# A change to a kernel

A Trainium2 kernel in raw Bass. Each change is traced through the code before it is run; then its result is given, and at the end why.

## The inputs

From the reference program:

~~~python
D_MODEL = 1024
BATCH = 1
SEQ = 256
DEPTH = 2
GRID_W = 64
CTX_LEN = 256
HEAD_DIM = 64
NORM_EPS = 1e-6
POOL_WIDTH = D_MODEL // 4
POOL_WINDOWS = (2, 4, 8, 16)
POOL_GROUP = POOL_WIDTH // 4
GLA_WIDTH = D_MODEL // 4
GLA_DK = 64
GLA_DV = 64
GLA_HEADS = GLA_WIDTH // GLA_DV
GLA_GATE_RANK = 16
GLA_GATE_NORM = 16.0
GLA_CHUNK = 64
ATTN_WIDTH = D_MODEL // 2
ATTN_Q_HEADS = ATTN_WIDTH // HEAD_DIM
ATTN_KV_HEADS = ATTN_Q_HEADS // 4
ATTN_KV_WIDTH = ATTN_KV_HEADS * HEAD_DIM
Q_BLOCK = 128
ROPE_THETA = 10000.0
MLP_HIDDEN = 4 * D_MODEL
IN_SIZES = (POOL_WIDTH,
            GLA_HEADS * GLA_DK, GLA_HEADS * GLA_DK,
            GLA_WIDTH, GLA_WIDTH,
            GLA_GATE_RANK, GLA_GATE_RANK,
            ATTN_WIDTH, ATTN_KV_WIDTH, ATTN_KV_WIDTH)
IN_WIDTH = sum(IN_SIZES)
MIX_WIDTH = POOL_WIDTH + GLA_WIDTH + ATTN_WIDTH
FOX_HEADS = 4
FOX_HEAD_DIM = 64
MOBA_HEADS = 4
MOBA_HEAD_DIM = 64
MOBA_BLOCK = 256
MOBA_TOPK = 3
MOBA_Q_CHUNK = 32
MLA_HEADS = 8
def setup_inputs(seed=0):
    out = dict(first_inputs(seed))
    for name, value in second_inputs(seed + 1).items():
        if name != "x":
            out[name + "_2"] = value
    return out
def setup_inputs(seed=0):
    import zlib
    import numpy as np
    out = dict(_drawn_inputs(seed))
    spreads = {}
    factors = {'g_mix': 3.351,
     's_pool': 3.046,
     'b_gate': 8.0,
     'g_gla': 8.0,
     'g_q': 8.0,
     'g_k': 8.0,
     'g_q_lat_2': 4.394}
    for name, (base, spread) in spreads.items():
        noise = np.random.default_rng([zlib.crc32(name.encode()), seed]).standard_normal(out[name].shape)
        drawn = base * np.exp(spread * noise) if base else spread * noise
        out[name] = __import__('jax').numpy.asarray(drawn.astype(out[name].dtype))
    for name, factor in factors.items():
        out[name] = (out[name] * factor).astype(out[name].dtype)
    return out
~~~

## The kernel

This version passes the check below. Parts that the changes do not touch are left out, as marked.

~~~python
import math
import numpy as np
import concourse.bass as bass
from concourse import mybir
from contextlib import ExitStack
D = 1024
P = 128
KT = D // P
L = 2
S = 256
TS = S // P
MODC = 512
# ... lines 13 to 16 left out
EPS = 1e-6
# ... lines 18 to 27 left out
CONST = [("ident", 128), ("up16", 128), ("lo16", 128), ("after16", 128), ("before16", 128), ("up", 128),
# ... lines 29 to 53 left out
def vectors(i):
    return 2 if i == 0 else 1
BESIDE1 = [16, 12]
def loads():
    out, mods = MODS[:NFIRST - 1] + [("in1", 0, 0)] + MODS[NFIRST - 1:NFIRST], MODS[NFIRST:]
    def take(m):
        got = mods[:m]
        del mods[:m]
        return got
# ... lines 63 to 70 stand in the diff
    for l in range(L):
        ins = [("in2", l, c) for c in range(len(CH2))]
        out += [("par2a", l, 0)] + take(1) + ins[:3] + [("par2b", l, 0)] + take(1) + ins[3:] + take(2)
        out += [("out2", l, h) for h in range(2)]
        out += [("up2", l, c) for c in range(F2 // 256)]
        out += [("down2", l, c) for c in range(2 * len(HC2))]
    assert not mods
    return out
LOADS = loads()
PLACE = {key: i for i, key in enumerate(key for key in LOADS if key[0][:3] != "par")}
# ... lines 81 to 88 left out
def in1_jobs(l):
    out = []
    for c, (c0, c1) in enumerate(CH1):
        for t in range(4):
            lo, hi = 0, c1 - c0
            if l == L - 1 and t >= 2 and c not in (0, 2):
                continue
            out.append((c, t, lo, hi, "va"[len(out) % 2]))
    return out
def jobs_until(l, c):
    return sum(job[0] < c for job in in1_jobs(l))
# ... lines 100 to 105 stand in the diff
    out = []
    for p, pair in enumerate(pairs1(l)):
        if pair[2] == 0:
            out += [[(p, 0)], [(p, 1)]]
        elif p % 2 == 0:
            out += [[(p, 0), (p + 1, 0)], [(p, 1), (p + 1, 1)]]
    return out
def placed(l, p, e):
# ... lines 114 to 121 stand in the diff
AHEAD = 4
STATES = [((2, 3), (3, 2)), ((3, 0), (2, 1)), ((0, 1), (1, 0))]
SCALE2 = {"fox": 1.0, "moba": 0.125, "mla": 96.0 ** -0.5}
def counter():
    seen = {}
    def nth(sem, k=1):
        seen[sem.name] = seen.get(sem.name, 0) + k
        return seen[sem.name]
    return nth
def trunks(nc, a, out):
# ... lines 132 to 137 left out
    with ctx:
# ... lines 139 to 145 left out
        arena = sb("arena", [P, ARENA])
# ... lines 147 to 151 left out
        GA = sb("GA", [P, 2, D])
# ... lines 153 to 164 left out
        la = GA[:, :, :].rearrange("p a (b n) -> p (a b) n", b=2)
# ... lines 166 to 178 left out
        def const(name):
            at, n = cons_at[name]
            return cons[:, at:at + n]
        ident = const("ident")
        ones = const("ones")
# ... lines 184 to 201 left out
        def mixer_views(l):
            own = SPLITS.index(("out1", l, 1)) % 2
# ... lines 204 to 209 left out
        def features(t):
            at = (AQ, AQ + 256) if t % 2 == 0 else (GK, GQ)
            both, rest_ = u[:, :, at[0]:at[0] + 256], u[:, :, at[1]:at[1] + 256]
            return both, both[:, :, 0:P], both[:, :, P:2 * P], rest_[:, :, 0:P], rest_[:, :, P:2 * P]
        qT = actT[:, 0:4, :]
        kT = actT[:, 4:6, :]
# ... lines 216 to 259 left out
        names = """cons_in slot_read par_in ga_in m_filled t5_stored t5_in out_stored
            v_filled v_emptied a_filled a_emptied s_filled s_emptied g_filled g_emptied v_step a_step
            gla_ready ms_ready rstd_ready pool_ready cexp_ready cT_ready sums_ready modT_ready
            x_in gf_in x_ready sq_ready xn_ready zlog_ready la_ready exps_in exps_out qk_ready
            ke_ready AT_ready gexp_ready aq_ready nm_ready mixt_ready hid_ready hsq_ready whi_ready w_ready acth_ready act_ready actp_ready
            fneg_ready flog_ready lf_ready qa_ready lat_ready heads_ready p2_ready sg_ready mixh_ready late_in half_ready gsq_ready p_filled p_emptied rinv_ready high_ready spread_ready""".split()
        (cons_in, slot_read, par_in, ga_in, m_filled, t5_stored, t5_in, out_stored,
         v_filled, v_emptied, a_filled, a_emptied, s_filled, s_emptied, g_filled, g_emptied, v_step, a_step,
         gla_ready, ms_ready, rstd_ready, pool_ready, cexp_ready, cT_ready, sums_ready, modT_ready,
         x_in, gf_in, x_ready, sq_ready, xn_ready, zlog_ready, la_ready, exps_in, exps_out, qk_ready,
# ... lines 270 to 289 left out
        def upper(key):
            if key[0] == "out1" and key[2] == 0:
# ... lines 292 to 305 left out
        def par1(name):
# ... lines 307 to 319 left out
        t5rows = la
        gf = params[:, 1024:2048]
        mark = {}
# ... lines 323 to 325 left out
        def updates(kind, l):
            if kind == "par1":
                return sum(2 * len(tiles1(i)) for i in range(l))
            return updates("par1", L) + TS + 2 * TS * l
        block = ctx.enter_context(nc.Block())
        @block.sync
        def _(sp):
# ... lines 333 to 335 left out
            for key in LOADS:
                kind, l, c = key
                if kind == "par1":
                    if l > 0:
                        sp.wait_ge(x_ready, updates(kind, l))
                    sp.dma_start(params[:, 0:p1n], a["par1"][l]).then_inc(par_in, 16)
# ... lines 342 to 372 left out
                elif kind in ("out1", "out2"):
                    w = a["w_out"] if kind == "out1" else a["w_out_2"]
# ... lines 375 to 388 left out
                elif kind == "down2":
                    half, (k0, k1) = c // 3, HC2[c % 3]
                    src = a["w_down_2"][l, k0 * P:k1 * P, half * MODC:(half + 1) * MODC]
                    sp.dma_start(full[:, 0:k1 - k0, :], src.rearrange("(k p) n -> p k n", p=P))\
# ... lines 393 to 397 left out
        def _(pe):
# ... lines 399 to 401 left out
            rings = {"v": (VB, v_filled, v_emptied), "a": (AB, a_filled, a_emptied), "s": (SB, s_filled, s_emptied),
                     "g": (GB, g_filled, g_emptied), "p": (PB, p_filled, p_emptied)}
            def take(r):
                banks, filled, emptied = rings[r]
                if k[r] >= len(banks):
                    pe.wait_ge(emptied, k[r] - len(banks) + 1)
                k[r] += 1
                return banks[(k[r] - 1) % len(banks)], filled
# ... lines 410 to 412 left out
            def mm(out_, lhsT, rhs, start=True, stop=True, inc=None):
                ins = nc.tensor.matmul(out_, lhsT, rhs, start=start, stop=stop)
                if inc is not None:
                    ins.then_inc(inc, 1)
                elif k["unread"]:
                    ins.then_inc(slot_read, 1)
                    k["unread"] -= 1
            def tr(out_, in_, inc=None):
                n = in_.shape[0]
                ins = nc.tensor.transpose(out_, in_, ident[0:n, 0:n])
                if inc is not None:
                    ins.then_inc(inc, 1)
                elif k["unread"]:
                    ins.then_inc(slot_read, 1)
# ... lines 427 to 435 left out
            def three(out_, lhs, rhs, first, last, inc=None):
                mm(out_, lhs[0], rhs[0], first, False)
                mm(out_, lhs[0], rhs[1], False, False)
                mm(out_, lhs[1], rhs[0], False, last, inc)
            def linear(out_, lhs, rhs, inc, order=range(KT), mixed=False):
                for i in order:
# ... lines 442 to 447 left out
                    three(out_, lhs(i), rhs(i), i == order[0], i == order[-1], inc if i == order[-1] else None)
            def contract(out_, lhs, rhs, inc, n=KT):
                for i in range(n):
                    mm(out_, lhs(i), rhs(i), i == 0, i == n - 1, inc if i == n - 1 else None)
            def fill():
                if not due:
                    return
                key = due.pop(0)
                b = next(b for b in range(2 * L + 1) if key in batch(b))
                at = batch(b).index(key)
                through()
                if at == 0 and b > 0:
                    pe.wait_ge(sums_ready, b)
                slot_wait(pe, key)
                w = slot(key).rearrange("p (k n) -> p k n", n=MODC)
                c = cpad[:, 0 if key[0] == "mod1" else 1, :, 30 - 2 * at:62 - 2 * at]
                for i in range(KT):
                    g = 32 * (i % 4)
                    mm(MB[g:g + 32, :], c[:, i, :], w[:, i, :], at == 0 and i < 4,
                       key == batch(b)[-1] and i >= 4, m_filled if i == KT - 1 else None)
            def mod_columns(b):
# ... lines 469 to 471 left out
                for j in range(4):
                    mm(bk[:, 32 * j:32 * j + n], part_sums[:, b % 2, j * P:(j + 1) * P], const("each32")[:, 0:n],
                       inc=filled if j == 3 else None)
            def gate(i, part, vec, half):
# ... lines 476 to 478 left out
                mm(bk[:, :], const("each32")[:, one:one + 1].broadcast_to([P, P]), part_sums[:, b % 2, :], inc=filled)
            def gates_of(i):
                return [(vec, half) for half in range(2) for vec in range(vectors(i))]
            def turn(tiles, width, src):
                for ft in range(KT):
                    b, filled = take("va"[ft % 2])
                    for n, t in enumerate(tiles):
# ... lines 486 to 492 left out
            def beside_in1(l, j):
                if j == jobs_until(l, 1):
# ... lines 495 to 501 left out
                for t in gate_tiles(l, j, 1):
                    done("s", mark["rT", l])
                    b, filled = take("s")
                    mm(b[:, :], rT[:, t * P:(t + 1) * P], par1("wg")[0:33, :], inc=filled)
                    mark["z", l, t] = k["s"]
            def heads(l):
                pe.wait_ge(aq_ready, nth(aq_ready))
                tiles = tiles1(l)
                for g in range(2):
                    b, filled = take("v")
                    for t in range(4):
                        for e in range(2):
                            mm(b[64 * e:64 * e + 64, t * P:(t + 1) * P], u[:, t, AK + 64 * g:AK + 64 * g + 64],
                               ident, inc=filled if t == 3 and e == 1 else None)
                for j in range(4):
                    b, filled = take("aavv"[j])
                    for n, t in enumerate(tiles):
# ... lines 519 to 535 stand in the diff
                tiles = tiles1(l)
                for col in (GQ, GK):
                    for hp in range(2):
                        b, filled = take("a")
                        for n, t in enumerate(tiles):
                            tr(b[:, t * P:(t + 1) * P], u[:, t, col + P * hp:col + P * (hp + 1)],
                               filled if n == len(tiles) - 1 else None)
                mark["gT", l] = k["a"]
            def states(l):
                pe.wait_ge(ke_ready, nth(ke_ready))
                ke4 = VIEWS1[l][2]
                for pair in STATES:
                    for d, (t, _) in enumerate(pair):
                        b, filled = take("v")
                        for h in range(4):
                            mm(b[64 * (h % 2):64 * (h % 2) + 64, 64 * (h // 2):64 * (h // 2) + 64],
                               ke4[:, t, 256 * d + 64 * h:256 * d + 64 * h + 64],
                               u[:, t, GV + 64 * h:GV + 64 * h + 64], inc=filled if h == 3 else None)
                mark["St", l] = k["v"]
            def logs(l, t):
                b, filled = take("a")
                for d in range(2):
                    for hp in range(2):
                        j = 2 * d + hp
                        mm(b[:, j * P:(j + 1) * P], la[:, t, j * P:(j + 1) * P],
                           const("up16" if d == 0 else "lo16"), inc=filled if j == 3 else None)
                mark["bT", l, t] = k["a"]
            def gated_scores(l, t):
                pe.wait_ge(qk_ready, nth(qk_ready))
                qk64, qk32, qd, kd = features(t)[1:]
                for par_ in range(2):
                    po = 64 * par_
                    b, filled = take("v")
                    for hp in range(2):
                        o = P * hp
                        def block_(j0, at, n, kk, qq, d, i0, inc=None):
                            mm(b[j0:j0 + n, at:at + n], kk[po:po + 64, 2 * d + hp, j0:j0 + n],
                               qq[po:po + 64, 2 * d + hp, i0:i0 + n], inc=inc)
# ... lines 574 to 581 left out
            def gated_values(l, t):
# ... lines 583 to 585 left out
                for par_ in range(2):
                    po = 64 * par_
                    b, filled = take("v")
                    for hp in range(2):
                        h = 2 * hp + par_
                        o_ = b[:, 64 * hp:64 * hp + 64]
                        dirs = [d for d in range(2) if not (d == 0 and t == 2) and not (d == 1 and t == 3)]
                        mm(o_, AT[:, 2 * par_ + hp, :], u[:, t, GV + 64 * h:GV + 64 * h + 64], True, False)
                        for d in dirs:
                            j = 2 * d + hp
                            last = d == dirs[-1]
                            mm(o_, qi[po:po + 64, j, :], St[po:po + 64, t, 64 * j:64 * j + 64], False, last,
                               filled if last and hp == 1 else None)
            def pooling(l):
                n = S if l == L - 1 else 512
                band = par1("band").rearrange("p (t g n) -> p t g n", t=2, g=4)
# ... lines 602 to 609 stand in the diff
                                   band[:, t, 2 * g + par_, :], t == 0, t == 1, filled if end else None)
                mark["mT", l] = k["a"]
            def pooled(l):
                n = S if l == L - 1 else 512
                done("a", mark["mT", l])
                for g in range(2):
                    b, filled = take("v")
                    mm(b[:, 0:n], par1("wpool").rearrange("p (g n) -> p g n", g=2)[:, g, :], mT[:, g, 0:n],
                       inc=filled)
                mark["pool", l] = k["v"]
            def gated_turned(l, t):
                pe.wait_ge(gla_ready, nth(gla_ready))
                b, filled = take("a")
# ... lines 623 to 634 stand in the diff
                for c in range(4):
                    tr(b[:, c * P:(c + 1) * P], Pr[:, i % 2, c * P:(c + 1) * P], filled if c == 3 else None)
                mark["PT", l, i] = k["a"]
            def values1(l, p):
                t, hp, k0 = pairs1(l)[p]
                PT = VIEWS1[l][5]
                done("a", mark["PT", l, placed(l, p, 1)[0]])
                b, filled = take("v")
                n = (512 - k0) // P
                for c in range(n):
                    for e in range(2):
                        i, h = placed(l, p, e)
                        mm(b[64 * e:64 * e + 64, 0:P], V1[:, k0 // P + c, 64 * (hp // 2):64 * (hp // 2) + 64],
                           PT[:, i % 4, (2 * h + c) * P:(2 * h + c + 1) * P], c == 0, c == n - 1)
                pe.wait_ge(rinv_ready, nth(rinv_ready))
                for e in range(2):
                    at = 2 * (p % 2) + e
                    mm(b[64 * e:64 * e + 64, P:2 * P], rinv[:, at:at + 1].broadcast_to([P, 64]), ident,
                       inc=filled if e == 1 else None)
                mark["pv", l, p] = k["v"]
            def mixer1(l):
                n, tiles = len(steps1(l)), tiles1(l)
                logs(l, 0)
                states(l)
                heads(l)
                gated_heads(l)
                done("s", k["s"])
                done("g", k["g"])
                at1["p"] = k["p"]
# ... lines 664 to 685 stand in the diff
                            if t + 1 in tiles:
                                logs(l, t + 1)
                            gated_scores(l, t)
                        if i == w + 1:
# ... lines 690 to 696 stand in the diff
                normed([0, 1, 2, 3], 2 * l)
                last_c, w = -1, None
                for j, (c, t, lo, hi, r) in enumerate(in1_jobs(l)):
                    if c != last_c:
                        last_c, w = c, weights(("in1", l, c))
                    b, filled = take(r)
                    linear(b[:, 0:hi - lo], lambda i: [x[:, i, t * P:(t + 1) * P] for x in (actT_r, act_lo_r)],
# ... lines 704 to 712 stand in the diff
                gate(l, 2, *gates.pop(0))
                for half in range(2):
                    w = weights(("out1", l, half))
                    for t in tiles1(l):
                        b, filled = take("v")
                        linear(b[:, :], lambda i: [x[:, i, t * P:(t + 1) * P] for x in (actT_r, act_lo_r)],
                               lambda i: [x[:, i, :] for x in w], filled, mixed=half + t == 0)
                        if gates:
                            gate(l, 2, *gates.pop(0))
# ... lines 722 to 724 left out
                for q in range(4):
# ... lines 726 to 733 left out
                    if l == 0:
                        fill()
# ... lines 736 to 744 left out
                    if l == 0:
                        fill()
                through()
            def layer2(l):
                fill()
# ... lines 750 to 768 left out
                def scores(j):
# ... lines 770 to 775 left out
                    for e, h in enumerate(hs):
# ... lines 777 to 782 left out
                        mm(b[:, n * e:n * e + n], lhs, rhs, inc=filled if h == hs[-1] else None)
# ... lines 784 to 789 left out
                def values(j):
# ... lines 791 to 793 left out
                    for e, h in enumerate(hs):
# ... lines 795 to 798 left out
                def pair_turned(pr):
                    b, filled = take("v")
                    for i in range(2):
                        ft = 2 * pr + i
                        for t in range(TS):
                            mm(b[:, S * i + t * P:S * i + (t + 1) * P], mix2[:, t, ft * P:(ft + 1) * P],
                               diag2[:, 2 * pr + t, :], inc=filled if i == 1 and t == 1 else None)
                    mark["mix2", l, pr] = k["v"]
                def latents_turned(t, r):
                    b, filled = take(r)
                    for i in range(4):
                        mm(b[:, i * P:(i + 1) * P], mix2[:, t, (4 + i) * P:(5 + i) * P], diag2[:, 4 + t, :],
                           inc=filled if i == 3 else None)
# ... lines 812 to 817 left out
                mm(b[:, 0:4], const("up"), lf[:, 0, :])
                mm(b[:, 4:8], ones, lf[:, 0, :], True, False)
                mm(b[:, 4:8], const("up"), lf[:, 1, :], False, True, filled)
# ... lines 821 to 832 left out
                fill()
# ... lines 834 to 842 left out
                for t in range(TS):
# ... lines 844 to 847 left out
                    for n in range(2):
                        b, filled = take("a")
                        mm(b[:, :], ckvT[:, t * P:(t + 1) * P], wkv[:, 512 * n:512 * (n + 1)], inc=filled)
# ... lines 851 to 853 left out
                fill()
# ... lines 855 to 859 left out
                fill()
# ... lines 861 to 924 left out
                for half in range(2):
                    banks = [take("v") for t in range(TS)]
                    mark["y", l, 2 + half] = k["v"]
                    for c, (k0, k1) in enumerate(HC2):
                        w = weights(("down2", l, 3 * half + c))
                        for t, (b, filled) in enumerate(banks):
                            for i in range(k0, k1):
                                if t == 0 and half == 0:
                                    pe.wait_ge(hid_ready, nth(hid_ready))
                                three(b[:, :], [x[:, i, t * P:(t + 1) * P] for x in (hid2_hi, hid2_lo_r)],
                                      [x[:, i - k0, :] for x in w], i == 0, i == 21, filled if i == 21 else None)
# ... lines 936 to 941 left out
            for _ in range(NFIRST - 1):
                fill()
            for h in range(4):
                b, filled = take("v")
                mm(b[:, :], t5col[:, h, :], t5hot, inc=filled)
            fill()
# ... lines 948 to 953 left out
        def _(dve):
# ... lines 955 to 957 left out
            def step(ins, signal=v_step):
                ins.then_inc(signal, 1)
                dve.wait_ge(signal, nth(signal))
            def filled(r="v"):
                banks, s = {"v": (VB, v_filled), "s": (SB, s_filled), "g": (GB, g_filled)}[r]
                n = nth(s)
                dve.wait_ge(s, n)
                return banks[(n - 1) % len(banks)]
            def emptied(ins, r="v"):
                ins.then_inc(v_emptied if r == "v" else s_emptied, 1)
# ... lines 968 to 971 left out
            def power(ins, at, n):
                ins.then_inc(ms_ready, 1)
                handed.append(("power", at, n))
                dve.wait_ge(rstd_ready, nth(rstd_ready))
            def rstd(parts):
                for i, (at, n, div) in enumerate(parts):
                    ins = v.tensor_scalar(ms[:, at:at + n], ss[:, at:at + n], 1.0 / div, EPS, ALU.mult, ALU.add)
                    if i < len(parts) - 1:
                        step(ins)
                power(ins, parts[0][0], parts[-1][0] + parts[-1][1] - parts[0][0])
            def mod_columns(b):
                n = len(batch(b))
                bk = filled()
                of = const("bias").rearrange("p (m j) -> p m j", j=4)
# ... lines 986 to 1062 left out
            def aq_norm(l, t):
# ... lines 1064 to 1066 left out
                if h0 == 0:
                    step(tt(x[:, 0:8, :], x[:, 0:8, :], bc(par1("g_q"), 1, 8), ALU.mult))
                xk = x[:, 8 - h0:10 - h0, :]
                step(tt(xk, xk, bc(par1("g_k"), 1, 2), ALU.mult), aq_ready if t == 3 else v_step)
            def aq_rope(t):
                table = const("rope1").rearrange("p (t c a f) -> p t c a f", t=2, c=2, a=2)
# ... lines 1073 to 1076 left out
            def beside_in1(l, j):
                first, k_done = jobs_until(l, 1), jobs_until(l, 2)
                if j == first:
# ... lines 1080 to 1084 left out
                    step(v.tensor_copy(rT[0:32, :], b[0:32, :]), s_emptied)
                for t in gate_tiles(l, j, 3):
                    dve.wait_ge(zlog_ready, nth(zlog_ready))
                    step(tt(la[:, t, :], la[:, t, :], zt[t % 2], ALU.subtract), la_ready if t == 3 else v_step)
                for t in gate_tiles(l, j, 1):
                    b = filled("s")
                    step(v.tensor_scalar(la[:, t, :], b[:, :], 0.0, None, ALU.min))
                    step(v.scalar_tensor_tensor(out=zt[t % 2], in0=la[:, t, :], scalar=2.0, in1=b[:, :],
                                                op0=ALU.mult, op1=ALU.subtract), s_emptied)
                t = j - jobs_until(l, 1) - 1
                if t in tiles1(l):
                    dve.wait_ge(a_emptied, mark["job", l, j - 1][1])
# ... lines 1097 to 1105 left out
                    if t < TS:
                        aq_rope(t)
            def heads(l):
                n = P * len(tiles1(l))
                for g in range(2):
                    b = filled()
                    step(v.tensor_copy(kT[:, g, :], b[:, :]), v_emptied)
                for j in (2, 3):
# ... lines 1114 to 1123 stand in the diff
            def states(l):
                St, dec = VIEWS1[l][6], VIEWS1[l][8]
                for n, pair in enumerate(STATES):
                    for d, (t, to) in enumerate(pair):
                        b = filled()
                        for hp in range(2):
                            j = 2 * d + hp
                            o = St[:, to, 64 * j:64 * j + 64]
                            part = b[:, 64 * hp:64 * hp + 64]
                            if n == 0:
                                ins = v.tensor_copy(o, part)
                            else:
                                ins = v.scalar_tensor_tensor(out=o, in0=St[:, t, 64 * j:64 * j + 64],
                                                             scalar=dec[:, 4 * t + j:4 * t + j + 1], in1=part,
                                                             op0=ALU.mult, op1=ALU.add)
                            step(ins, v_emptied if hp == 1 else v_step)
            def differences(l, t):
                dve.wait_ge(a_emptied, mark["bT", l, t])
# ... lines 1142 to 1168 left out
            def masked(l, t):
                AT, atb = VIEWS1[l][3], VIEWS1[l][7]
                for pr in range(2):
                    b = filled()
                    main = b[:, 0:256].rearrange("p (h i) -> p h i", h=2)
                    step(tt(AT[:, 2 * pr:2 * pr + 2, :], main, bc(const("mask_f"), 1, 2), ALU.mult))
                    diag = b[:, 256:320].rearrange("p (h i) -> p h i", h=2)
                    step(tt(atb[:, 2 * pr:2 * pr + 2, :], diag, bc(const("mask_b"), 1, 2), ALU.mult), v_emptied)
# ... lines 1177 to 1191 left out
            def gate_values(l):
# ... lines 1193 to 1197 left out
                step(v.scalar_tensor_tensor(out=g4, in0=g4, scalar=0.5, in1=bc(par1("g_gla"), 1, 4 * n),
# ... lines 1199 to 1210 left out
            def largest1(l, i):
                heads = steps1(l)[i]
# ... lines 1213 to 1215 left out
                x = PB[(n - 1) % 3][:, :].rearrange("p (e n) -> p e n", e=len(heads))
                o = slice(at, at + len(heads))
# ... lines 1218 to 1223 left out
            def attended(l, p):
                t, hp, k0 = pairs1(l)[p]
# ... lines 1226 to 1228 left out
            def mixer1(l):
                n, tiles = len(steps1(l)), tiles1(l)
# ... lines 1231 to 1233 left out
                heads(l)
                largest1(l, 0)
                differences(l, 0)
                for i in range(n + 1):
                    if i + 1 < n:
                        largest1(l, i + 1)
                    for t in tiles:
                        w = WEIGHTED1[l][t]
                        if i == w:
                            if t == 0:
                                dve.wait_ge(a_emptied, mark["gT", l])
                            weighted(l, t)
                        if i == w + 1:
                            masked(l, t)
                            if t + 1 in tiles:
                                differences(l, t + 1)
                        if i == w + 2:
                            if t == 0:
                                gate_values(l)
                            gated_out(l, t)
                        if i == w + 3:
# ... lines 1255 to 1261 stand in the diff
                    for p in ended(l, i):
                        inverse_sums(l, p)
                    for p in ended(l, i - 1):
                        attended(l, p)
                    if i == n - 1:
                        mixed_rest(l, range(0, 4))
                    if i == n:
                        mixed_rest(l, range(4, 8))
            def residual1(tiles, half, gates, behind=None, late=None):
# ... lines 1271 to 1281 left out
            def layer1(l):
# ... lines 1283 to 1288 left out
                for j, (c, t, lo, hi, r) in enumerate(in1_jobs(l)):
                    if c != last_c and l > 0:
                        split(after(("in1", l, c)))
                    if r == "v":
                        b = filled()
                        c0 = CH1[c][0]
                        if c == 0:
                            step(v.tensor_copy(V1[:, t, :], b[:, AV - c0:hi]))
                            hi = AV - c0
                        step(v.tensor_copy(u[:, t, c0 + lo:c0 + hi], b[:, 0:hi - lo]), v_emptied)
                    beside_in1(l, j)
# ... lines 1300 to 1307 stand in the diff
                n = P * len(tiles1(l))
                modulate(l, 1)
                dve.wait_ge(ga_in, nth(ga_in, 32))
                gates = gates_of(l)
                gate(*gates.pop(0))
                for half in range(2):
                    split(after(("out1", l, half)))
                    residual1(tiles1(l), half, gates, (lambda t: norm_tile(t, 2 * l + 1)) if half else None)
# ... lines 1316 to 1385 left out
            def layer2(l):
# ... lines 1387 to 1390 left out
                dve.wait_ge(a_emptied, mark["in2", l, 0, 1])
# ... lines 1392 to 1402 left out
                for t in range(TS):
                    for i, (c0, c1, g) in enumerate(((CQ, CKV, "g_q_lat"), (CKV, KR, "g_kv_lat"))):
# ... lines 1405 to 1433 left out
                table = const("rope2").rearrange("p (t c f) -> p t c f", t=2, c=2)
# ... lines 1435 to 1445 left out
                def largest(j):
# ... lines 1447 to 1449 left out
                    if q == 0:
                        mask = t5[:, :, P:S] if kind == "moba" else bc(const("causal")[:, P:S], 1, 4)
                        x = SP[:, j % 2, :].rearrange("p (h n) -> p h n", h=4)
                        step(tt(x, b[:, :].rearrange("p (h n) -> p h n", h=4), mask, ALU.add), s_emptied)
                        step(v.tensor_reduce(mx[:, at:at + 4], x, X_AXIS, ALU.max))
                    else:
                        for e, h in enumerate(hs):
                            mask = t5[:, h, :] if kind == "moba" else const("causal")
                            step(v.tensor_tensor_reduce(out=SP[:, j % 2, S * e:S * e + S], in0=b[:, S * e:S * e + S],
                                                        in1=mask, scale=1.0, scalar=-3.0e38, op0=ALU.add, op1=ALU.max,
                                                        accum_out=mx[:, at + e:at + e + 1]),
                                 s_emptied if e == 1 else v_step)
# ... lines 1462 to 1486 left out
                def rest_latents(t, b, signal):
                    dve.wait_ge(mixh_ready, nth(mixh_ready))
                    for i in range(4):
                        ins = rest2(4 + i, slice(t * P, (t + 1) * P), b[:, i * P:(i + 1) * P])
                        if i < 3:
                            step(ins)
                        else:
                            ins.then_inc(signal, 1)
# ... lines 1495 to 1506 left out
                if l == 0:
                    dve.wait_ge(t5_in, 16)
                    step(tt(t5[:, :, :], t5[:, :, :], bc(const("causal"), 1, 4), ALU.add))
                dve.wait_ge(a_emptied, mark["kv", l])
# ... lines 1511 to 1549 left out
                rest_latents(1, AB[(mark["mix2", l, 3] - 1) % 2], a_emptied)
                residual2([[("out2", l, 0)], [("out2", l, 1)]], lambda t: norm_tile(t, 2 * (L + l) + 1))
                turned([0, 1], act2_lo, act2_lo_r)
                for m in range(F2 // P):
# ... lines 1554 to 1559 left out
                    step(v.scalar_tensor_tensor(out=hid2_lo[:, m, :], in0=g, scalar=0.5, in1=b[:, S:512],
                                                op0=ALU.mult, op1=ALU.mult), s_emptied)
# ... lines 1562 to 1589 left out
        def _(act):
            nth = counter()
            at1 = {}
            def step(ins, signal=a_step):
                ins.then_inc(signal, 1)
                act.wait_ge(signal, nth(signal))
            def filled(r="a"):
                banks, s = (AB, a_filled) if r == "a" else (SB, s_filled)
                n = nth(s)
                act.wait_ge(s, n)
                return banks[(n - 1) % len(banks)]
            def f(o, x, func, **kw):
                return nc.scalar.activation(o, x, func, **kw)
# ... lines 1603 to 1629 left out
            def normed(tiles, n):
# ... lines 1631 to 1635 left out
                for ft in range(1, KT, 2):
                    b = filled()
                    for s in range(len(tiles) // 2):
                        last = s == len(tiles) // 2 - 1
                        step(f(lo[:, ft, S * s:S * s + S], b[:, S * s:S * s + S], ACT.Identity,
                               scale=modT[:, 1, ft, s:s + 1], bias=modT[:, 0, ft, s:s + 1]),
                             a_emptied if last else a_step)
# ... lines 1643 to 1655 left out
            def mixed_high(l, ks):
                n = P * len(tiles1(l))
                for i in ks:
                    if i < 2:
                        act.wait_ge(v_emptied, mark["pool", l])
                    elif i >= 4:
                        act.wait_ge(v_emptied, mark["pv", l, len(pairs1(l)) - 8 + i])
                    step(f(actT_r[:, i, 0:n], M[:, i, 0:n], ACT.Copy), high_ready)
            def softplus(x, out_):
                step(f(x, x, ACT.Exp))
                step(f(x, x, ACT.Ln, bias=1.0), out_)
            def beside_in1(l, j):
                tiles = gate_tiles(l, j, 2)
                for t in tiles:
                    act.wait_ge(s_emptied, mark["z", l, t])
                    step(f(zt[t % 2], zt[t % 2], ACT.Exp))
                for t in tiles:
                    step(f(zt[t % 2], zt[t % 2], ACT.Ln, bias=1.0), zlog_ready)
            def heads(l):
                n = P * len(tiles1(l))
# ... lines 1676 to 1688 stand in the diff
                    for hp in range(2):
                        b = filled()
                        step(f(dst[:, hp, 0:n], b[:, 0:n], ACT.Copy, scale=scale), a_emptied)
            def logs(l, t):
                b = filled()
                step(f(bT[:, :, :], b[:, :].rearrange("p (j n) -> p j n", j=4), ACT.Copy), a_emptied)
            def exponents(l, t):
                act.wait_ge(exps_in, nth(exps_in))
                qk96, qk64, qk32, qd, kd = features(t)
                step(f(qk96, qk96, ACT.Exp))
                step(f(kd, qd, ACT.Exp, scale=-1.0))
                step(f(qd, qd, ACT.Exp))
                step(f(VIEWS1[l][4][t % 2], bT[:, :, :], ACT.Exp), exps_out)
# ... lines 1702 to 1704 left out
            def pooling(l):
                n = P * len(tiles1(l))
                for g in range(2):
                    b = filled()
                    step(f(mT[:, g, 0:n], b[:, 0:n], ACT.Copy), a_emptied)
            def gated_turned(l, t):
                b = filled()
                step(f(M[:, 2:4, t * P:(t + 1) * P], b[:, 0:256].rearrange("p (k n) -> p k n", k=2), ACT.Copy),
                     a_emptied)
            def exponents1(l, i):
                heads = steps1(l)[i]
                act.wait_ge(nm_ready, nth(nm_ready))
                b, w = PB[(at1["p"] + i) % 3], 512 // len(heads)
                for n, (p, e) in enumerate(heads):
                    at, to = 2 * (i % 4) + n, 2 * (p % 4) + e
                    step(f(Pr[:, i % 2, w * n:w * n + w], b[:, w * n:w * n + w], ACT.Exp, bias=nm[:, at:at + 1],
                           scale=0.125, accum_out=rsum[:, to:to + 1]), p_emptied if n == len(heads) - 1 else a_step)
            def turned1(l, i):
                b = filled()
                if i >= 4:
                    act.wait_ge(v_filled, mark["pv", l, steps1(l)[i - 4][-1][0]])
                step(f(VIEWS1[l][5][:, i % 4, :], b[:, :], ACT.Copy), a_emptied)
# ... lines 1727 to 1730 left out
            def mixer1(l):
                n, tiles = len(steps1(l)), tiles1(l)
# ... lines 1733 to 1735 left out
                heads(l)
# ... lines 1737 to 1739 left out
                for i in range(n + 1):
                    if i + 1 < n:
                        exponents1(l, i + 1)
                    for t in tiles:
                        w = WEIGHTED1[l][t]
# ... lines 1745 to 1754 left out
                    for t in tiles[:-1]:
                        if i == WEIGHTED1[l][t] + 2:
# ... lines 1757 to 1759 left out
                    if i == WEIGHTED1[l][-1]:
                        gate_loads(2 * l)
                    if i == SUMS1[l]:
                        sums(l + 1)
                    if i - HALVES1[l] in (0, 1):
                        split_part(("out1", l, 0), i - HALVES1[l])
# ... lines 1766 to 1771 left out
            def layer1(l):
# ... lines 1773 to 1779 left out
                for j, (c, t, lo, hi, r) in enumerate(in1_jobs(l)):
                    if c != last_c and l > 0:
                        split(after(("in1", l, c)))
                    if r == "a":
                        b = filled()
                        c0 = CH1[c][0]
                        if c == 0:
                            step(f(V1[:, t, :], b[:, AV - c0:hi], ACT.Copy))
                            hi = AV - c0
                        step(f(u[:, t, c0 + lo:c0 + hi], b[:, 0:hi - lo], ACT.Copy), a_emptied)
                    beside_in1(l, j)
# ... lines 1791 to 1800 stand in the diff
                for half in range(2):
                    split(after(("out1", l, half)))
                normed(tiles1(l), 2 * l + 1)
                tiles = slice(0, len(tiles1(l)))
                for q in range(4):
                    for c in (2 * q, 2 * q + 1):
                        split(after(("up1", l, c)))
                        for m in (1, 3):
                            i = 4 * (c % 2) + m
                            b = filled()
                            low = hid_lo[:, tiles, i, :]
                            step(f(low, b[:, 0:n].rearrange("p (t n) -> p t n", n=P), ACT.Relu), a_emptied)
# ... lines 1813 to 1816 left out
            def layer2(l):
# ... lines 1818 to 1820 left out
                step(f(lat[:, 1, :], b[:, 0:LAT], ACT.Copy), a_emptied)
# ... lines 1822 to 1826 left out
                step(f(ka[:, 4:8, 0:64], b[:, 256:512].rearrange("p (h c) -> p h c", h=4), ACT.Copy), a_emptied)
                split(after(("in2", l, 2)))
                b = filled()
                step(f(qkm[:, 1, :], b[:, :], ACT.Copy), a_emptied)
                def turned_heads(dst, rows, hp):
                    b = filled()
                    step(f(dst[0:rows, 2 * hp:2 * hp + 2, :], b[0:rows, :].rearrange("p (h n) -> p h n", h=2),
                           ACT.Copy), a_emptied)
                def exponents2(j):
# ... lines 1836 to 1838 left out
                    for e, h in enumerate(hs):
                        x = SP[:, j % 2, n * e:n * e + n]
                        step(f(x, x, ACT.Exp, bias=nm[:, at + e:at + e + 1], scale=SCALE2[kind]),
                             p2_ready if h == hs[-1] else a_step)
                def weights_turned(j):
                    b = filled()
                    step(f(PT2[j % 2], b[:, :], ACT.Copy), a_emptied)
# ... lines 1846 to 1851 left out
                for t in range(TS):
                    for n in range(2):
# ... lines 1854 to 1857 left out
                        step(f(vv[:, t, 4 * n:4 * n + 4, 0:64], kv[:, :, 1, :], ACT.Copy), a_emptied)
# ... lines 1859 to 1866 left out
                step(f(vfm[:, 1, :, 0:64], b[:, :].rearrange("p (h c) -> p h c", c=64), ACT.Copy), a_emptied)
# ... lines 1868 to 1904 left out
                nth(s_filled, len(STEPS2))
                nth(a_emptied)
# ... lines 1907 to 1923 left out
            step(f(csig[:, :], cols[:, 0:24], ACT.Exp, scale=-1.0), cexp_ready)
# ... lines 1925 to 1959 left out
def constants():
# ... lines 1961 to 1964 left out
    out["up16"] = (t <= j) / 16.0
# ... lines 1966 to 1990 left out
    for g, w in enumerate((2, 4, 8, 16)):
# ... lines 1992 to 1996 left out
def kernel(**inputs):
# ... lines 1998 to 2008 left out
    par1 = np.zeros((L, P, sum(n for _, n in PAR1)), np.float32)
# ... lines 2010 to 2014 left out
    for l in range(L):
        put(par1[l], at1, "band", band)
# ... lines 2017 to 2019 left out
        put(par1[l], at1, "wg", wg)
# ... lines 2021 to 2024 left out
        put(par1[l], at1, "wpool", wp.reshape(P, 256))
        for n in ("g_q", "g_k", "g_gla"):
            put(par1[l], at1, n, x[n][l][None, :])
# ... lines 2028 to 2031 left out
    arrays = {"cons": cons, "cols": cols, "t5hot": hot, "par1": par1, "par2": par2}
# ... lines 2033 to 2049 left out
~~~

## The check

Each version is built for the chip and then run in the instruction-level simulator with its race detector on. The run must end, and the outputs must be finite and agree with the reference within bounds. A version can fail by a data race, a semaphore race, a deadlock, NaN or inf, wrong values, a read of memory that it has not written, or a refusal by the build. The simulator fills memory that was never written with NaN and refuses most reads of bytes that still belong to an earlier tile. The race detector takes semaphore waits and drains, with what follows from them, as order. Queue order serves between TensorE's matmuls and transposes, except in the row-tile case below; on another engine it does not order a compute instruction's write after an earlier compute instruction's read, whatever the distance. It also counts as data races, when nothing orders them, two engines on one PSUM bank and 32-partition quadrant, reads included; two matmuls from different row tiles of one tiling mode into one bank and quadrant; and two Pool instructions in which different Q7 cores both read or both write the same 16 partitions, the cores being counted from each operand's start partition. A wait on an engine's compute instruction covers its earlier compute instructions. Most reads of SBUF or PSUM bytes last written under another tensor's name are refused, padding included.

## Change 1, to the kernel above

~~~diff
--- before.py
+++ after.py
@@ -63,8 +63,8 @@
     for l in range(L):
         ins = [("in1", l, c) for c in range(len(CH1)) if (l, c) != (0, 0)]
         early = 2 - (l == 0)
-        out += ins[:early] + [("par1", l, 0)] + ins[early:] + take(BESIDE1[l])
-        out += [("out1", l, h) for h in range(2)]
+        out += ins[:early] + [("par1", l, 0)] + ins[early:] + take(BESIDE1[l] - 1)
+        out += [("out1", l, 0)] + take(1) + [("out1", l, 1)]
         for q in range(4):
             for kind in ("up1", "down1"):
                 out += [(kind, l, 2 * q + i) for i in range(2)] + take(1 if l == 0 else 0)
@@ -100,6 +100,8 @@
 def gate_tiles(l, j, behind):
     n = j - jobs_until(l, 1) - behind
     return [n, n + 1] if n in (0, 2) else []
+def decay_tiles(l, t):
+    return [t] if l < L - 1 else [2 * t, 2 * t + 1]
 def pairs1(l):
     return [(2 * s + q, hp, 256 * s) for s in range(2 if l < L - 1 else 1) for q in range(TS) for hp in range(4)]
 def steps1(l):
@@ -114,8 +116,8 @@
     return next((i, heads.index((p, e))) for i, heads in enumerate(steps1(l)) if (p, e) in heads)
 def ended(l, i):
     return [p for p in range(len(pairs1(l))) if placed(l, p, 1)[0] == i]
-WEIGHTED1, FILLS1 = [[1, 6, 11, 16], [1, 7]], [range(0, 14), (0, 1, 2, 3, 4, 5, 8, 9, 10, 11)]
-SUMS1, HALVES1 = [17, 6], [20, 12]
+WEIGHTED1, FILLS1 = [[1, 6, 11, 16], [1, 7]], [(0, 1, 2, 3, 5, 6, 7, 9, 11, 12, 14, 16, 18, 20), (0, 1, 2, 4, 5, 6, 8, 9, 11, 13)]
+SUMS1, COLUMNS1, HALVES1 = [21, 7], [22, 13], [20, 12]
 STEPS2 = [(kind, part[0], part[1]) for kind in ("fox", "moba")
           for part in (((0, 1, 2, 3), 0), ((0, 1), 1), ((2, 3), 1))]
 STEPS2 += [("mla", (0, 1, 2, 3), 0), ("mla", (4, 5, 6, 7), 0)] + [("mla", (h, h + 1), 1) for h in (0, 2, 4, 6)]
@@ -519,17 +521,19 @@
                         tr(b[:, t * P:(t + 1) * P], u[:, t, AQ + P * j:AQ + P * (j + 1)],
                            filled if n == len(tiles) - 1 else None)
                     mark["qT", l, j] = k["aavv"[j]]
-            def decays(l):
-                b, filled = take("a")
-                for t in range(4):
-                    for j in range(4):
-                        mm(b[:, 4 * t + j:4 * t + j + 1], la[:, t, j * P:(j + 1) * P], const("up16")[:, P - 1:P],
-                           inc=filled if t == 3 and j == 3 else None)
-                for t in range(4):
+            def decays(l, tiles):
+                if tiles[0] == 0:
+                    pe.wait_ge(la_ready, nth(la_ready))
+                    mark["decs", l] = take("s")
+                whole, whole_filled = mark["decs", l]
+                for t in tiles:
                     b, filled = take("a")
                     mm(b[:, 0:256], const("after16"), la[:, t, 0:256])
                     mm(b[:, 256:512], const("before16"), la[:, t, 256:512], inc=filled)
-                mark["dec", l] = k["a"] - 4
+                    mark["dec", l, t] = k["a"]
+                    for j in range(4):
+                        mm(whole[:, 4 * t + j:4 * t + j + 1], la[:, t, j * P:(j + 1) * P],
+                           const("up16")[:, P - 1:P], inc=whole_filled if t == 3 and j == 3 else None)
             def gated_heads(l):
                 done("v", mark["job", l, len(in1_jobs(l)) - 1][0])
                 done("a", mark["job", l, len(in1_jobs(l)) - 1][1])
@@ -602,8 +606,8 @@
                 for g in range(2):
                     b, filled = take("a")
                     for s in range(n // S):
-                        for par_ in range(2):
-                            for t in range(2):
+                        for t in range(2):
+                            for par_ in range(2):
                                 end = s == n // S - 1 and par_ == 1 and t == 1
                                 mm(b[64 * par_:64 * par_ + 64, S * s:S * s + S],
                                    u[:, 2 * s + t, PL + P * g + 64 * par_:PL + P * g + 64 * par_ + 64],
@@ -623,12 +627,14 @@
                 for i in range(2):
                     tr(b[:, i * P:(i + 1) * P], u[:, t, PL + i * P:PL + (i + 1) * P], filled if i == 1 else None)
             def scores1(l, i):
-                heads = steps1(l)[i]
-                b, filled = take("p")
-                for n, (p, e) in enumerate(heads):
-                    t, hp, k0 = pairs1(l)[p]
-                    mm(b[:, 256 * n:256 * n + 512 - k0], qT[64 * e:64 * e + 64, hp, t * P:(t + 1) * P],
-                       kT[64 * e:64 * e + 64, hp // 2, k0:512], inc=filled if n == len(heads) - 1 else None)
+                both = [(s_, take("p")) for s_ in (i, i + 1)]
+                for n in range(len(steps1(l)[i])):
+                    for s_, (b, filled) in both:
+                        heads = steps1(l)[s_]
+                        p, e = heads[n]
+                        t, hp, k0 = pairs1(l)[p]
+                        mm(b[:, 256 * n:256 * n + 512 - k0], qT[64 * e:64 * e + 64, hp, t * P:(t + 1) * P],
+                           kT[64 * e:64 * e + 64, hp // 2, k0:512], inc=filled if n == len(heads) - 1 else None)
             def turned1(l, i):
                 pe.wait_ge(p_emptied, at1["p"] + i + 1)
                 b, filled = take("a")
@@ -664,22 +670,23 @@
                 done("a", mark["qT", l, 1])
                 done("v", mark["qT", l, 3])
                 scores1(l, 0)
-                scores1(l, 1)
                 fill()
                 fill()
                 for i in range(n + 1):
-                    if i + 2 < n:
-                        scores1(l, i + 2)
                     if i == 1:
                         pooling(l)
                     if i == 2:
                         pooled(l)
-                    if i in FILLS1[l]:
+                    if i in FILLS1[l] and i not in WEIGHTED1[l]:
                         fill()
                     if i < n:
                         turned1(l, i)
+                    if i % 2 == 0 and i + 2 < n:
+                        scores1(l, i + 2)
                     for p in ended(l, i - 1):
                         values1(l, p)
+                    if i in FILLS1[l] and i in WEIGHTED1[l]:
+                        fill()
                     for t in tiles:
                         w = WEIGHTED1[l][t]
                         if i == w:
@@ -690,7 +697,7 @@
                             gated_values(l, t)
                         if i == w + 3:
                             gated_turned(l, t)
-                    if i == n - 3:
+                    if i == COLUMNS1[l]:
                         mod_columns(l + 1)
                 done("p", k["p"])
             def layer1(l):
@@ -704,9 +711,8 @@
                            lambda i: [x[:, i, lo:hi] for x in w], filled)
                     mark["job", l, j] = k["v"], k["a"]
                     beside_in1(l, j)
-                    if j == jobs_until(l, 4):
-                        pe.wait_ge(la_ready, nth(la_ready))
-                        decays(l)
+                    if c == 4:
+                        decays(l, decay_tiles(l, t))
                 through()
                 mixer1(l)
                 gates = gates_of(l)
@@ -1114,10 +1120,10 @@
                     b = filled()
                     step(v.tensor_copy(qT[:, j, 0:n], b[:, 0:n]), v_emptied)
                 dve.wait_ge(a_emptied, mark["qT", l, 1])
-            def decays(l):
+            def decays(l, tiles):
                 ke4 = VIEWS1[l][2]
-                for t in range(4):
-                    dve.wait_ge(a_emptied, mark["dec", l] + 1 + t)
+                for t in tiles:
+                    dve.wait_ge(a_emptied, mark["dec", l, t])
                     for d in range(2):
                         o = ke4[:, t, 256 * d:256 * (d + 1)]
                         step(tt(o, o, u[:, t, GK:GV], ALU.mult), ke_ready if t == 3 and d == 1 else v_step)
@@ -1255,7 +1261,7 @@
                             gated_norm(l, t)
                     if i == 2:
                         pooled(l)
-                    if i == n - 2:
+                    if i == COLUMNS1[l] + 1:
                         mod_columns(l + 1)
                     if i - HALVES1[l] in (1, 2):
                         split_part(("out1", l, 0), i - HALVES1[l] - 1)
@@ -1300,8 +1306,11 @@
                     if c != last_c and l == 0:
                         split(after(("in1", l, c)))
                     last_c = c
-                    if j == jobs_until(l, 4) + 1:
-                        decays(l)
+                    if c == 4 and t > 0:
+                        decays(l, decay_tiles(l, t - 1))
+                decays(l, [3] if l < L - 1 else [2, 3])
+                nth(s_filled)
+                nth(s_emptied)
                 mixer1(l)
                 if l == L - 1:
                     handed.append(("t5load",))
@@ -1676,13 +1685,16 @@
                 for j in (0, 1):
                     b = filled()
                     step(f(qT[:, j, 0:n], b[:, 0:n], ACT.Copy), a_emptied)
-            def decays(l):
+            def decays(l, tiles):
                 ke4, dec = VIEWS1[l][2], VIEWS1[l][8]
-                b = filled()
-                step(f(dec, b[:, 0:16], ACT.Exp), a_emptied)
-                for t in range(4):
+                for t in tiles:
                     b = filled()
                     step(f(ke4[:, t, :], b[:, :], ACT.Exp), a_emptied)
+                if tiles[-1] == 3:
+                    nth(s_filled, 5)
+                    nth(s_emptied, 5)
+                    b = filled("s")
+                    step(f(dec, b[:, 0:16], ACT.Exp), s_emptied)
             def gated_heads(l):
                 n = P * len(tiles1(l))
                 for dst, scale in ((VIEWS1[l][0], 0.125), (VIEWS1[l][1], 1.0)):
@@ -1791,10 +1803,8 @@
                     if c != last_c and l == 0:
                         split(after(("in1", l, c)))
                     last_c = c
-                    if j == jobs_until(l, 4):
-                        decays(l)
-                nth(s_filled, 5)
-                nth(s_emptied, 5)
+                    if c == 4:
+                        decays(l, decay_tiles(l, t))
                 mixer1(l)
                 if l == L - 1:
                     act.dma_start(gf, a["g_final"].partition_broadcast(P)).then_inc(gf_in, 16)
~~~

### Trace

1. Hunks in order.
- `loads()`: one mod load moves behind `("out1", l, 0)`; the order of slot loads changes.
- `decay_tiles`: new helper giving the tiles per job of chunk 4.
- `FILLS1`, `SUMS1`, `COLUMNS1`: new iteration numbers for fills, `sums` and `mod_columns`.
- PE `decays`: per tile; the 16 decay columns move from an "a" bank to an "s" bank (`mark["decs", l]`), signalled once.
- `pooling`: loops over `t` and `par_` swap.
- `scores1`: two steps per call, two "p" banks, matmuls alternating between them.
- PE `mixer1`: `scores1` on even `i` after `turned1`; fills moved around.
- PE `layer1`: `decays` per chunk-4 job.
- DVE `decays`, `mixer1`, `layer1`: per-tile waits, `COLUMNS1`, two bare `nth` counts.
- ACT `decays`, `layer1`: ke4 exponentials first, `dec` last, from "s".

2. Load order. Does the number of mods match the fills? Layer 0: two fills before the loop plus 14 entries is 16, and the loads give 15 + 1. Layer 1: 2 + 10 is 12, and the loads give 11 + 1. The last fill is at `i` = 20 (13), while `split_part` of out1 half 0 starts on ACT at 20 (12) and on DVE at 21 (13). How `through`, `slot_wait` and the sync queue release a slot is in left-out lines, so this stays open without a finding.

3. Fills against sums. ACT calls `sums` at 21 (7) and PE `mod_columns` at 22 (13); DVE takes it at 23 (14). For layer 0 the last fill precedes 21. Layer 1 has fills both before and after `sums` at 7, just as before the change with 6. Fills by then are 2 + 6 (0,1,2,4,5,6), with 7 not a fill; before the change they were 2 + 6 by iteration 5 or 6. The counts agree at eight.

4. `pooling`. Does the swap break accumulation? Per `s` the order is now (t0,par0), (t0,par1), (t1,par0), (t1,par1). par 0 writes partitions 0–63 and par 1 64–127, so the starts clear different quadrants, as the Trainium skill states that the clear covers the bank by the quadrants written. The `s` = 1 start comes after the `s` = 0 sums are whole and clears bits only, not data. `end` is still the last matmul. Closed.

5. `scores1`. With n = 24 (layer 0: 16 single-head steps and 8 two-head steps) and n = 16 (layer 1), `(i, i + 1)` always pairs equal lengths. The three PB banks: call 0 takes steps 0 and 1. At `i` = 0 step 2 takes the third bank, and step 3 waits for `emptied` 1 beyond the base, which `turned1(l, 0)` already waited for. At `i` = 2, steps 4 and 5 need 2 and 3; `turned1(l, 2)` waits for 3. At `i` = 22 the guard `i + 2 < n` is false. Could it hang? DVE `largest1(i + 1)` needs step i + 1, scored no later than iteration i − 1, and `turned1(i)` needs only `exponents1(i)`, which ACT issues at the head of i − 1. No cycle. Alternation puts e = 0 and e = 1 (row tiles 0 and 64) in different banks, and within one call each bank sees one `e`. No collision.

6. Moved fills write the mod bank and read slots; order within PE is queue order. Nothing else changes there.

7. PE `decays`, layer 0: t = 0 waits `la_ready`, takes "s" number 6 (five earlier: one for `rT`, four for `z`). Each t takes an "a" bank, sets `mark["dec", l, t]`, then writes columns 4t..4t+3 of `whole`. The signal is on t = 3, j = 3. Each column is a lone started matmul, so clearing bits harms nothing. Layer 1 has chunk-4 jobs t = 0, 1 only, giving [0,1] and [2,3]. All four tiles are covered in both layers.

8. Ring order on ACT: the job's bank if `r == "a"`, then the decay bank, the order PE takes them. The "s" counts: ACT adds 5 and then `filled("s")` waits for 6 and uses the same bank index. DVE uses five and counts one more. The next layer begins at 6 on both. Is an increment of `s_emptied` ambiguous between DVE and ACT? ACT's sixth follows `s_filled` 6, which follows `la_ready`, which DVE issues after its fifth. Ordered. `done("s", k["s"])` in `mixer1` covers the bank before the "p" ring is used.

9. DVE `decays`: layer 0 does [0], [1], [2] inside the loop and [3] after; layer 1 does [0,1] then [2,3]. Each `dve.wait_ge(a_emptied, mark["dec", l, t])` covers the ke4 exponential. `u[:, t, GK:GV]` comes from chunks before 4, since the earlier code used all four tiles already at the second chunk-4 job. Fine.

10. Who orders `dec`? ACT writes it with `step(f(dec, b[:, 0:16], ACT.Exp), s_emptied)`, now after the four ke4 exponentials. DVE reads it in `states`: `scalar=dec[:, 4 * t + j:4 * t + j + 1]` for n = 1 and 2. Before the change the `dec` exponential stood ahead of the ke4 ones on ACT, so the DVE wait on the last decay bank covered it. Now the wait on `mark["dec", l, 3]` covers only the ke4 exponential, and `dec` comes after that on ACT.

11. Is there another path to DVE? After `decays(l, [3] ...)` stand `nth(s_filled)` and `nth(s_emptied)`: counters only, no `wait_ge`. Through PE: `states` waits `ke_ready`, raised by DVE itself, and then takes "v" banks emptied by DVE. `logs(l, 0)` before it takes an "a" bank; with two banks it waits for the count one below t = 3's, so it does not reach `dec` either. `done("s", k["s"])` comes only after `states`, `heads` and `gated_heads`. DVE's `states` must stand before `heads(l)`, because PE fills their "v" banks in that order, and `dve.wait_ge(a_emptied, mark["qT", l, 1])` comes at the end of `heads`. What `through()` and the three left-out DVE lines do is not shown; nothing in the change adds a wait there, and the earlier code needed none.

12. The Trainium skill's architecture page says engines run in parallel and meet only through semaphores. ACT's short exponential probably finishes in time, so the values would come out right, but the order is missing on every schedule.

13. Weighing: rings, scores, pooling and counts hold. The unseen slot release after the moved mod load is a lesser risk. The forecast is a data race on `dec` between ACT's exponential and DVE's first `scalar_tensor_tensor` in `states` of layer 0.

Verdict before the run: it fails with a data race (chance of passing: 17 in 100).

### Result

The version failed with a data race.

~~~text
RaceCondition: Single-core race (core 0)
READ(arena) without proper synchronization with prior op WRITE(arena) which is Activation instruction #54, but this READ is only synchronized with Activation instructions through #53.
Prior Instruction I-15120 : ACT Activation wait:S[s_filled]>=6 out=[dt.float32@arena_set+20224:[[20608, 128], [1, 16]]] in=[dt.float32@twin_set+512:[[1024, 128], [1, 16]], 0, 1, 0] func=ActivationFunctionType.Exp  update:S[s_emptied]++1
Current Instruction I-11152 : DVE TensorScalarPtr wait:S[v_filled]>=22 out=[dt.float32@arena_set+18560:[[20608, 128], [1, 64]]] in=[dt.float32@arena_set+19328:[[20608, 128], [1, 64]], dt.float32@arena_set+20236:[[20608, 128], [1, 1]], dt.float32@bank1_set:[[512, 128], [1, 64]]] op0=AluOpType.mult reverse0=False op1=AluOpType.add reverse1=False apply_transpose=False is_tensor_scalar_addr=False is_scalar_tensor_tensor=True is_tensor_tensor_scan=False negate_second_output=False  update:S[v_step]++1
~~~

## Trying a fix

Steps 10 and 11 found this fault: ACT's write of `dec` (Activation #54, `s_filled` 6, arena 20224) is unordered before DVE's read at 20236, column 12, since DVE is synchronized only through #53. DVE must wait where it merely counts `nth(s_emptied)`; that keeps the new exponential order.

~~~diff
--- before.py
+++ after.py
@@ -1311,5 +1311,5 @@
                 decays(l, [3] if l < L - 1 else [2, 3])
                 nth(s_filled)
-                nth(s_emptied)
+                dve.wait_ge(s_emptied, nth(s_emptied))
                 mixer1(l)
                 if l == L - 1:
~~~

DVE raises and counts `s_emptied` five times per layer, so the new wait asks for 6 in layer 0 and 12 in layer 1, exactly ACT's `dec` increments. ACT needs only `s_filled` from PE, whose decay matmuls need nothing from DVE's `mixer1`, so no cycle forms. All reads in `states` follow. The remaining risk is a second fault behind the first, chiefly in the left-out slot release or the moved fills and sums. Chance of passing: 85 in 100.

The patched version passed the check.

The run confirms that nothing else failed behind this race in the simulator; the patched version was not run on a chip. The wait asks for the `dec` write's own increment, so it cures the fault and keeps the whole change. It gives up one overlap: DVE cannot start the n = 0 copies of `states` before `dec` is written. A wait ahead of n = 1 in `states` would be another place.

## Why change 1 failed

The rule comes from the Trainium skill's architecture overview: engines run in parallel, and unsynchronised access to the same memory is a real hazard. A wait on one engine's compute instruction covers its earlier compute instructions, not its later ones. Before the change the `dec` exponential stood earlier on ACT than the four ke4 exponentials, so `dve.wait_ge(a_emptied, mark["dec", l] + 1 + t)` covered it too. A chip could read stale decays without that order (not run).

The trace in hindsight. Steps 10 and 11 decided it and hold, and the count of 6 in steps 7 and 8 holds too.

Step 5 is false in "`turned1(i)` needs only `exponents1(i)`": the printed lines also call `take("a")`, which waits for an emptied "a" bank. That does not touch the fault.

Step 6's "Nothing else changes there", like step 2, depends on slot handling in left-out lines. Step 9 infers from the old code which chunks fill `u`. Step 12's "probably finishes in time" is a guess, not run. The patched version keeps the moved load, fills, pooling and paired scores, so its pass settles the doubts of steps 2, 6 and 9 together, and for the simulator alone. It says nothing of the timing guessed in step 12.

To carry over. When a change moves one engine's write behind others on its queue, recheck every consumer that was covered by a wait on those others, and do not take a bare counter call such as `nth` for a wait: where the order is needed and nothing else gives it, the call must stand inside one.
